# A change to a kernel

A Trainium2 kernel in raw Bass. Each change is traced through the code before it is run; then its result is given, and at the end why.

## The inputs

From the reference program:

~~~python
D_MODEL = 1024
BATCH = 1
SEQ = 256
DEPTH = 2
MIX_WIDTH = D_MODEL
GM_HEADS = 4
GM_WIDTH = MIX_WIDTH // 2
GM_HEAD_DIM = GM_WIDTH // GM_HEADS
GM_CHUNK = 128
GLA_HEADS = 4
GLA_WIDTH = MIX_WIDTH - GM_WIDTH
GLA_DV = GLA_WIDTH // GLA_HEADS
GLA_KEY_WIDTH = GLA_WIDTH // 2
GLA_DK = GLA_KEY_WIDTH // GLA_HEADS
GLA_GATE_RANK = 16
GLA_TAU = 16.0
GLA_CHUNK = 64
IN_COLS = 2 * GM_WIDTH + 2 * GLA_KEY_WIDTH + 2 * GLA_WIDTH + GLA_GATE_RANK
D_FF = 2816
N_EXPERTS = 8
TOP_K = 2
D_FF_EXPERT = 3584
N_DENSE = (DEPTH + 1) // 2
N_MOE = DEPTH // 2
LN_EPS = 1e-5
RMS_EPS = 1e-6
DEEPNORM_ALPHA = (2 * DEPTH) ** 0.25
DEEPNORM_BETA = (8 * DEPTH) ** -0.25
GRID_W = 64
HEAD_DIM = 64
A_HEADS = 8
A_KV_HEADS = 2
B_HEADS = 8
B_KV_HEADS = 2
C_HEADS = D_MODEL // HEAD_DIM
Q_BLOCK = 128
WINDOW = 128
NA_KH = 8
NA_KW = 16
MEM_TOKENS = 256
MEM_HEADS = 4
MEM_HEAD_DIM = D_MODEL // MEM_HEADS
D_FF_2 = 256 * ((8 * D_MODEL // 3 + 255) // 256)
ROPE_THETA = 10000.0
N_ODD = DEPTH // 2
def setup_inputs(seed=0):
    out = dict(first_inputs(seed))
    for name, value in second_inputs(seed + 1).items():
        if name != "x":
            out[name + "_2"] = value
    return out
def setup_inputs(seed=0):
    import zlib
    import numpy as np
    out = dict(_drawn_inputs(seed))
    spreads = {}
    factors = {'gm_ln_b': 8.0,
     'gla_ba': 4.957,
     'ab_q_gain_2': 8.0,
     'ab_k_gain_2': 8.0,
     'ab_sink_2': 8.0,
     'c_rpb_2': 8.0}
    for name, (base, spread) in spreads.items():
        noise = np.random.default_rng([zlib.crc32(name.encode()), seed]).standard_normal(out[name].shape)
        drawn = base * np.exp(spread * noise) if base else spread * noise
        out[name] = __import__('jax').numpy.asarray(drawn.astype(out[name].dtype))
    for name, factor in factors.items():
        out[name] = (out[name] * factor).astype(out[name].dtype)
    return out
~~~

## The kernel

This version passes the check below. Parts that the changes do not touch are left out, as marked.

~~~python
import numpy as np
import concourse.bass as bass
from concourse import mybir
P = 128
F32 = mybir.dt.float32
F32R = mybir.dt.float32r
ALU = mybir.AluOpType
ACT = mybir.ActivationFunctionType
AX = mybir.AxisListType
T = 256
TT = T // P
D = 1024
# ... lines 13 to 24 left out
HD = 64
H2 = HD // 2
GRID_W, NA_KH, NA_KW = 64, 8, 16
ROWS = T // GRID_W
C_HEADS = D // HD
MEM_HEADS = 4
BIAS_ROWS = ROWS + 2
# ... lines 32 to 43 left out
PAIRS = [(i, i + 1) for i in range(0, C_HEADS, 2)]
# ... lines 45 to 47 left out
def build_constants():
    cols = []
    def add(name, a):
        a = np.asarray(a, np.float32).reshape(P, -1)
# ... lines 52 to 54 left out
    eye = np.eye(P, dtype=np.float32)
    add("identity", eye)
    q = np.arange(T).reshape(TT, P).T[:, :, None]
    add("window", np.where(np.abs(q - np.arange(T)) <= WINDOW, 0.0, NEG) * HD ** 0.5)
    w = np.arange(P)[:, None] % GRID_W
    first = np.clip(w - NA_KW // 2, 0, GRID_W - NA_KW)
    k = np.arange(GRID_W)[None]
    add("neighbours", np.where((k >= first) & (k < first + NA_KW), 0.0, NEG)[:, ::-1] * HD ** 0.5)
    t = np.arange(T)
    def angles(pos, dim):
        inv = np.float32(10000.0) ** (-np.arange(0, dim, 2, dtype=np.float32) / np.float32(dim))
        return pos.astype(np.float32)[:, None] * inv[None].astype(np.float32)
    ang_2d = np.concatenate([angles(t // GRID_W, HD // 2), angles(t % GRID_W, HD // 2)], axis=-1)
    for name, ang in (("2d", ang_2d), ("1d", angles(t, HD))):
        for f, both in (("cos", (np.cos(ang), np.cos(ang))), ("sin", (-np.sin(ang), np.sin(ang)))):
            add(f"{f}_{name}", np.concatenate(both, axis=-1).reshape(TT, P, HD).transpose(1, 0, 2))
    add("scan_keep", np.tile((np.arange(2 * T) % GLA_CHUNK != 0).astype(np.float32), (P, 1)))
    add("slot_number", np.tile(np.arange(SLOTS), (P, 1)))
    e = np.arange(N_EXP)
    add("earlier_expert", np.tile((e[None, :] < e[:, None]).astype(np.float32).reshape(1, -1), (P, 1)))
    return np.concatenate(cols, axis=1)
CONST_ARRAY = build_constants()
class Steps:
    def __init__(self, nc, name, counted, by=1):
# ... lines 79 to 82 left out
        self.by = by
# ... lines 84 to 91 left out
    def at(self, *key):
        if self.known:
            return self.sem, self.known[key]
        return self.sem, 1
# ... lines 96 to 99 left out
    def wait_ge(self, sem, value):
        if self.passed.get(sem, 0) < value:
            self.passed[sem] = value
            self.eng.wait_ge(sem, value)
class Program:
    def __init__(self, nc, a, out, counted):
# ... lines 106 to 121 left out
        self.small_landed = {st: self.steps(f"small_landed{st}", 16) for st in (0, 2, 3, 6, 9, 10)}
# ... lines 123 to 127 left out
    def steps(self, name, by=1):
        self.all_steps[name] = made = Steps(self.nc, name, self.counted, by)
        return made
    def landings(self, name):
        return [[self.steps(f"slot{i}{part}_{name}", 16) for part in ("", "h")] for i in range(RING)]
    def place_memory(self):
        nc = self.nc
        base = (nc.sbuf_base + 31) // 32 * 32
        at = [base]
        def put(name, shape, dt=F32):
            words = int(np.prod(shape[1:]))
# ... lines 139 to 204 left out
        def overlay(items):
            o = arena
            made, offset = {}, {}
            for name, shape, dt, same_as in items:
                words = int(np.prod(shape[1:]))
# ... lines 210 to 232 left out
        self.qkv, at_qkv = overlay([
# ... lines 234 to 236 left out
            ("bias", [P, C_HEADS, BIAS_ROWS, GRID_W], F32, None), ("p2", [P, TT, T], F32, None),
# ... lines 238 to 249 left out
        self.mem_row, self.mem_hi, self.mem_lo = (
            over(name, [P, *shape], dt, at_qkv["bias"] + i * D * TT * 4)
# ... lines 252 to 260 left out
    def plan_slots(self):
        a = self.a
        alpha = float(np.float32(ALPHA))
# ... lines 264 to 275 left out
        for st, stage in enumerate(self.stages):
# ... lines 277 to 306 left out
        self.ring.square_blocks(st, [(w, c, kh) for w, c in blocks for kh in range(2)]
                                + [(wo, c, kh) for kh in range(2) for c in (0, 512)])
# ... lines 309 to 317 left out
class Ring:
# ... lines 319 to 321 left out
        self.slot, self.before = {}, {}
# ... lines 323 to 325 left out
    def square_blocks(self, st, blocks):
        for n, (w, col, kh) in enumerate(blocks):
            src = w[kh * 512:(kh + 1) * 512, col:col + 512].rearrange("(k p) n -> p k n", p=P)
            self.add((st, n), [("whole", src)])
# ... lines 330 to 351 left out
    def expert_chunks(self, st, times=1):
        a = self.p.a
        def up(q):
            e, col = q // NQ % N_EXP, q % NQ * FE
            for kq in range(4):
                self.add((st, "up", q, kq),
                         [(part, w[0][e][kq * 256:(kq + 1) * 256, col:col + FE].rearrange("(k p) n -> p k n", p=P))
                          for part, w in (("wide_gate", a["exp_w_gate"]), ("wide_up", a["exp_w_up"]))])
# ... lines 360 to 373 left out
    def place(self, mixers, halves, slots=range(RING)):
# ... lines 375 to 379 left out
        def come():
# ... lines 381 to 383 left out
            elif what[0] in halves:
                i, part = self.slot[what]
                half_free.append((i, part, ("used", what)))
# ... lines 387 to 395 left out
        for name in self.names:
            if name[0] in halves:
# ... lines 398 to 403 left out
                i, part, self.before[name] = half_free.pop(0)
                self.slot[name] = (i, part)
# ... lines 406 to 417 left out
    def where(self, name):
        i = self.slot[name]
        if isinstance(i, tuple):
            i, part = i
            return (self.p.raw, self.p.raw_hi)[part][i], self.landed[i][part]
        return self.p.raw[i], self.landed[i][0]
    def fetch(self, *names):
        p = self.p
        for name in names:
# ... lines 427 to 437 left out
            for view, src in self.load[name]:
                p.nc.sync.dma_start(views[view], src).then_inc(*landed.step((name, view)))
# ... lines 440 to 472 left out
def pe_turn_block(p, src, bank, *key):
    nc = p.nc
    for k in range(4):
        mm = nc.tensor.transpose(p.bank[bank][:, k * P:(k + 1) * P], src[:, k * P:(k + 1) * P], p.const("identity"))
# ... lines 477 to 488 left out
def pe_rows_block(p, st, n, tt, bank, hi, lo, name, x=False, between=None):
# ... lines 490 to 505 left out
def pe_transposed(p, st, n, banks, hi, lo, name):
    for kh in range(2):
        slot = (st, n + kh)
        w_hi, w_lo = p.ring.ready(slot)
        for b in range(2):
            for m in (2 * b, 2 * b + 1):
                for k in range(4):
                    kk = kh * 4 + k
                    w = slice(k * 512 + m * P, k * 512 + (m + 1) * P)
# ... lines 515 to 520 left out
def pe_transposed_part(p, st, n, b, bank, hi, lo, name, kh, m):
    slot = (st, n + kh)
    w_hi, w_lo = p.ring.ready(slot)
    for k in range(4):
        kk = kh * 4 + k
        w = slice(k * 512 + m * P, k * 512 + (m + 1) * P)
# ... lines 527 to 549 left out
def pe_out_projection(p, st, n, hi, lo, early=False):
# ... lines 551 to 554 left out
    if following == "mem":
        p.pe.wait_ge(*p.small_landed[st + 1].at("mem"))
# ... lines 557 to 597 left out
def pe_ffn_down(p, st, k, q, tt):
# ... lines 599 to 601 left out
    for j in range(2):
        for half in range(2):
            cols = slice(j * D + half * 512, j * D + (half + 1) * 512)
# ... lines 605 to 612 left out
def pe_tile_up(p, st, k, q, j, kh):
# ... lines 614 to 617 left out
    for m in range(2):
        for k4 in range(4):
            kk = kh * 4 + k4
            w = slice(k4 * 512 + m * FC + j * P, k4 * 512 + m * FC + (j + 1) * P)
# ... lines 622 to 630 left out
def pe_tile_down(p, st, k, q, j):
# ... lines 632 to 634 left out
    for tt in range(TT):
        for half in range(2):
            cols = slice(j * D + half * 512, j * D + (half + 1) * 512)
# ... lines 638 to 643 left out
def pe_ffn(p, st):
    order = ffn_order()
    for k, (q, part) in enumerate(order):
# ... lines 647 to 649 left out
        up(p, st, k, q, part, 0)
# ... lines 651 to 654 left out
        up(p, st, k, q, part, 1)
# ... lines 656 to 663 left out
def pe_gla(p, st, layer):
# ... lines 665 to 680 left out
    pe.wait_ge(*p.small_landed[st].at("gm_b"))
# ... lines 682 to 690 left out
    for jt in range(TT):
        for dt in range(2):
            out = p.bank[2 * jt + dt][:, :].rearrange("p (h i) -> p h i", h=2)
            for c in range(2 * jt, NCH):
                i = slice(c * GLA_CHUNK, (c + 1) * GLA_CHUNK)
# ... lines 696 to 711 left out
    def turn_cat(half, banks):
        for tt in range(TT):
            pe.wait_ge(*p.v.at("cat", st, half, tt))
            src = g["silu_g"] if half else g["u"]
            pe_turn_block(p, src[:, tt, :], banks[tt], "cat_turned", st, half, tt)
# ... lines 717 to 782 left out
def pe_attention(p, st, heads, items, prob, pT, meanwhile):
    m = len(items)
    pe_scores(p, st, heads, items[0])
    for j in range(m + 2):
# ... lines 787 to 792 left out
        for part in meanwhile.get(j, ()):
            part()
# ... lines 795 to 871 left out
def pe_router(p, st):
# ... lines 873 to 875 left out
    for tt in range(TT):
        if tt:
            pe_turn_rows(p, st - 1, 1)
        tokens = slice(tt * P, (tt + 1) * P)
# ... lines 880 to 910 left out
def pe_gather_two(p, group, part):
# ... lines 912 to 914 left out
    if part:
# ... lines 916 to 918 left out
    for n in range(4):
        k = part * 4 + n
# ... lines 921 to 924 left out
    mm.then_inc(*p.t.step(("gathered", first, part)))
# ... lines 926 to 951 left out
def pe_expert_turn(p, q):
# ... lines 953 to 957 left out
    for j in range(3):
        src = p.h[0][:, j * P:(j + 1) * P] if j < 2 else p.h[1][:, 0:P]
        mm = nc.tensor.transpose(p.bank[6][:, j * P:(j + 1) * P], src, p.const("identity"))
    mm.then_inc(*p.t.step(("h_turned", q)))
def pe_pair_down(p, st, q, frees=False):
# ... lines 963 to 979 left out
def pe_four_down(p, st, q, frees=True):
# ... lines 981 to 1006 left out
def pe_scatter(p, e, count):
# ... lines 1008 to 1012 left out
    for half in range(2):
        pe.wait_ge(*p.v.at("y_lo", e, half))
        for tt in range(TT):
            b, cols = SCATTER_BANK[tt, half], slice(half * 512, (half + 1) * 512)
# ... lines 1017 to 1042 left out
    pe_four_down(p, st, last, frees=False)
    pe_pair_down(p, st, last, frees=True)
    pe_scatter(p, count - 1, count)
def act_high_and(p, dst, src, *key):
    p.nc.scalar.activation(dst, src, ACT.Copy).then_inc(*p.s.step(key))
# ... lines 1048 to 1093 left out
def act_gla(p, st, layer):
# ... lines 1095 to 1112 left out
    act.wait_ge(*p.small_landed[st].at("gm_b"))
# ... lines 1114 to 1124 left out
    nc.scalar.activation(g["tmp_a"][:, :, :], g["tmp_a"][:, :, :], ACT.Ln, bias=1.0).then_inc(*p.s.step(("ln_z", st)))
# ... lines 1126 to 1139 left out
    for jt in range(TT):
        for dt in range(2):
            i = slice(jt * P, T)
            src = p.bank[2 * jt + dt][:, :].rearrange("p (h i) -> p h i", h=2)
            nc.scalar.activation(g["scoresT"][:, jt, 2 * dt:2 * dt + 2, i], src[:, :, i], ACT.Copy).then_inc(
# ... lines 1145 to 1164 left out
def act_attention(p, st, heads, items, prob, pT, cat_hi, meanwhile):
    act, nc = p.act, p.nc
    m = len(items)
    for j in range(m + 2):
        for i in items[j] if j < m else ():
            hd, P_ = heads[i], prob[i % PROB]
            act.wait_ge(*p.v.at("biased", st, i))
            for qt in range(TT):
                made = nc.scalar.activation(P_[:, qt, :], P_[:, qt, :], ACT.Exp, bias=p.att_stats[:, i, 0, qt:qt + 1],
                                            scale=-1.0, accum_out=p.att_stats[:, i, 1, qt:qt + 1])
            made.then_inc(*p.s.step(("soft", st, i)))
            if hd["sink"] is not None:
                nc.scalar.activation(p.att_stats[:, i, 2, :], p.att_stats[:, i, 0, :], ACT.Exp, bias=hd["sink"]).then_inc(
# ... lines 1178 to 1298 left out
def act_router_high(p, st):
    p.act.wait_ge(*p.small_landed[st].at("router"))
    act_high_and(p, p.router_hi[:, :, :], p.router_raw[:, :, :], "router_hi")
def act_router(p, st):
# ... lines 1303 to 1306 left out
    for n in range(4):
        cols = slice(n % 2 * 512, (n % 2 + 1) * 512)
# ... lines 1309 to 1315 left out
def act_expert_rows(p, group, part, into=None):
# ... lines 1317 to 1325 left out
    p.act.wait_ge(*p.t.at("gathered", group[0], part))
    for i, e in enumerate(group):
        for b in range(2):
            at = part * 4 + 2 * b
# ... lines 1330 to 1332 left out
        made.then_inc(*p.s.step(("xe", e, part)))
def act_experts(p, st, count, ahead=None):
# ... lines 1335 to 1344 left out
    def y_high(e):
        if e:
            act.wait_ge(*p.t.at("scattered", e - 1, 1, 1))
        for half in range(2):
            cols = slice(half * 512, (half + 1) * 512)
# ... lines 1350 to 1386 left out
def dve_low(p, dst, src, high, *key):
    p.nc.vector.tensor_tensor(dst, src, high.bitcast(F32), ALU.subtract).then_inc(*p.v.step(key))
def dve_x(p, st, tt):
    for half in range(2):
        n = 2 * tt + half
        at = slice(half * 4, half * 4 + 4), slice(tt * P, (tt + 1) * P)
# ... lines 1393 to 1417 left out
def dve_norm(p, st, tt):
    dve, nc = p.dve, p.nc
    dve.wait_ge(*p.gain_landed.at("bias", st))
    for half in range(2):
        cols = slice(half * 512, (half + 1) * 512)
# ... lines 1423 to 1463 left out
def dve_gla(p, st, layer):
# ... lines 1465 to 1524 left out
    for dt in range(2):
        for hh in range(2):
            part = slice(hh * HD, (hh + 1) * HD)
            nc.vector.scalar_tensor_tensor(
                out=g["q_heads"][part, dt, hh, :], in0=p.bank[0][part, dt * T:(dt + 1) * T],
                scalar=GLA_DK ** -0.5, in1=exp_b[part, dt, :], op0=ALU.mult, op1=ALU.mult)
# ... lines 1531 to 1537 left out
    for c in range(NCH):
        cs = slice(c * GLA_CHUNK, (c + 1) * GLA_CHUNK)
# ... lines 1540 to 1549 left out
    for tt in range(TT):
        for h in range(GM_HEADS):
            cols = slice(h * P, (h + 1) * P)
# ... lines 1553 to 1563 left out
    def cat(half):
        for tt in range(TT):
            for h in range(GLA_HEADS):
                cols = slice(h * P, (h + 1) * P)
# ... lines 1568 to 1612 left out
def dve_attention(p, st, heads, items, scale, prob, cat_hi, cat_lo, meanwhile):
    dve, nc = p.dve, p.nc
    m = len(items)
    for j in range(m + 3):
        for i in items[j] if j < m else ():
# ... lines 1618 to 1623 left out
            for qt in range(TT):
                bias = hd["bias"](qt)
                rows = lambda ap: ap.rearrange("p (m w) -> p m w", w=bias.shape[2])
                made = nc.vector.tensor_tensor_reduce(
                    out=rows(prob[i % PROB][:, qt, :]), in0=rows(p.bank[4 + i % 2][:, qt * T:(qt + 1) * T]), in1=bias,
# ... lines 1629 to 1651 left out
def dve_ab(p, st):
# ... lines 1653 to 1672 left out
    def rotate(kind, tt):
# ... lines 1674 to 1679 left out
        else:
            dve.wait_ge(*p.v.at("rms_scaled", st, tt))
            dve.wait_ge(*p.g.at("gained", st))
            for part, (h0, h1) in enumerate(((0, 8), (8, NH))):
                made = turn(0, tt, h0, h1, p.gained[:, part, 0, tt, :], p.gained[:, part, 1, tt, :])
# ... lines 1685 to 1804 left out
def dve_experts(p, st, count, first=0, ahead=None, between=None):
    dve, nc = p.dve, p.nc
    def add(e, halves=range(TT)):
# ... lines 1808 to 1810 left out
        for tt in halves:
            for half in range(2):
                part = p.rows[:, tt, half * 512:(half + 1) * 512]
# ... lines 1814 to 1816 left out
                nc.vector.scalar_tensor_tensor(out=part, in0=p.bank[SCATTER_BANK[tt, half]][:, :],
                                               scalar=p.gates[:, tt, e % N_EXP:e % N_EXP + 1], in1=part,
# ... lines 1819 to 1830 left out
    def y_low(e):
        for half in range(2):
            cols = slice(half * 512, (half + 1) * 512)
# ... lines 1834 to 1865 left out
def pool_load(p, landed, name, dst, src):
    p.nc.gpsimd.dma_start(dst, src).then_inc(*landed.step((name,)))
def pool_start(p):
# ... lines 1869 to 1874 left out
    pool_load(p, p.rows_landed, "gm_bs", p.params[0:8, :], a["gm_bs"].rearrange("l h t -> (l h) t"))
    pool_load(p, p.rows_landed, "gla_ba", p.params[8:12, :], a["gla_ba"].rearrange("l (k p) -> (l k) p", p=P))
    pool_load(p, p.rows_landed, "sink", p.sink[:, :], a["ab_sink_2"][0].partition_broadcast(P))
    pool_load(p, p.rows_landed, "q_gain", p.gains[:, 0, :], a["ab_q_gain_2"][0].partition_broadcast(P))
    pool_load(p, p.rows_landed, "k_gain", p.gains[:, 1, :], a["ab_k_gain_2"][0].partition_broadcast(P))
def pool_gain(p, st):
    pool, (gain, bias) = p.pool, p.stages[st][2:4]
    if st:
        pool.wait_ge(*p.v.at("rows", st - 1, 1, 1))
    if p.stages[st][0] == "moe":
        pool.wait_ge(*p.t.at("four_up", NQ * N_EXP - 1))
    for i, (name, src) in enumerate((("gain", gain), ("bias", bias))):
        p.nc.gpsimd.dma_start(p.gain[:, i, :], src.partition_broadcast(P)).then_inc(*p.gain_landed.step((name, st)))
def pool_power(p, x, half, *key):
    p.nc.gpsimd.tensor_tensor(x, x, half, ALU.pow).then_inc(*p.g.step(key))
def pool_rstd(p, st, tt):
    p.pool.wait_ge(*p.v.at("eps_added", st, tt))
    pool_power(p, p.rstd[:, tt:tt + 1], p.minus_half[:, 0:1], "rstd", st, tt)
def pool_gla_loads(p, st, layer):
    a, g, small = p.a, p.gla, p.small_landed[st]
    if st:
        p.pool.wait_ge(*p.t.at("acc", st - 1, 1, 1))
    pool_load(p, small, "a_raw", g["a_raw"][:, :, :], a["w_in"][layer][:, 2560:2576].rearrange("(k p) n -> p k n", p=P))
    pool_load(p, small, "wa2", g["wa2"][:, :], a["gla_wa2"][layer])
    pool_load(p, small, "ws", g["ws"][:, :, :], a["gm_ws"][layer].rearrange("h t s -> t h s"))
    pool_load(p, small, "gm_g", g["gm_g"][:, :], a["gm_ln_g"][layer].partition_broadcast(P))
    pool_load(p, small, "gm_b", g["gm_b"][:, :], a["gm_ln_b"][layer].partition_broadcast(P))
def pool_gla(p, st, layer):
    pool, nc, a, g = p.pool, p.nc, p.a, p.gla
    small = p.small_landed[st]
    nc.gpsimd.memset(g["k_for_chunk"][:, :, :, :], 0.0).then_inc(*p.g.step(("k_zero", st)))
    nc.gpsimd.memset(g["q_heads"][:, :, :, :], 0.0).then_inc(*p.g.step(("q_zero", st)))
    pool.wait_ge(*small.at("gm_b"))
    nc.gpsimd.affine_select(out=g["ws"][:, :, :], in_=g["ws"][:, :, :], compare_op=ALU.is_ge, fill=0.0, base=0,
                            pattern=[[0, GM_HEADS], [-1, P]], channel_multiplier=1).then_inc(*p.g.step(("ws_masked", st)))
    pool.wait_ge(*p.const_landed.at("consts"))
    pool.wait_ge(*p.v.at("v_eps_added", st, 0))
    pool.wait_ge(*p.v.at("v_eps_added", st, 1))
    pool_power(p, p.inv[:, 0:8], p.minus_half[:, 0:8], "v_rstd", st)
    pool.wait_ge(*p.v.at("v_centred", st))
    for tt in range(TT):
        nc.gpsimd.tensor_tensor(g["vg"][:, tt, :], g["vg"][:, tt, :], g["gm_g"][:, :], ALU.mult).then_inc(
            *p.g.step(("v_gained", st, tt)))
        pool.wait_ge(*p.g.at("v_gained", st, tt))
        nc.gpsimd.tensor_tensor(g["vg"][:, tt, :], g["vg"][:, tt, :], g["gm_b"][:, :], ALU.add).then_inc(
            *p.g.step(("v_normed", st, tt)))
    for jt in range(TT):
        sT = g["scoresT"][:, jt, :, jt * P:(jt + 1) * P]
        pool.wait_ge(*p.s.at("scores", st, jt, 1))
        nc.gpsimd.affine_select(out=sT, in_=sT, compare_op=ALU.is_ge, fill=0.0, base=0,
                                pattern=[[0, GLA_HEADS], [1, P]], channel_multiplier=-1).then_inc(
            *p.g.step(("scores_masked", st, jt)))
    pool.wait_ge(*p.t.at("ws_turned", st))
    pool_load(p, p.norm_g_landed, st, g["norm_g"][:, :], a["gla_norm_g"][layer].partition_broadcast(P))
    pool.wait_ge(*p.norm_g_landed.at(st))
    for tt in range(TT):
        if tt:
            pool.wait_ge(*p.v.at("o_mean_square", st))
            pool_power(p, p.inv[:, 0:8], p.minus_half[:, 0:8], "o_rstd", st)
        pool.wait_ge(*p.s.at("silu_g", st, tt))
        nc.gpsimd.tensor_tensor(g["silu_g"][:, tt, :], g["silu_g"][:, tt, :], g["norm_g"][:, :], ALU.mult).then_inc(
            *p.g.step(("gate_gained", st, tt)))
def pool_router(p, st):
    pool, nc = p.pool, p.nc
    pool.wait_ge(*p.t.at("cat_turned", st - 1, 1, 1))
    pool_load(p, p.small_landed[st], "router", p.router_raw[:, :, :], p.a["router_w"][0].rearrange("(k p) e -> p k e", p=P))
    nc.gpsimd.memset(p.before_me[:, :, :], 1.0).then_inc(*p.g.step(("before_me_ones",)))
    pool.wait_ge(*p.g.at("before_me_ones"))
    strict = p.before_me[:, 0, :]
    nc.gpsimd.affine_select(out=strict, in_=strict, compare_op=ALU.is_gt, fill=0.0, base=0, pattern=[[1, P]],
                            channel_multiplier=-1).then_inc(*p.g.step(("before_me",)))
def pool_ab(p, st):
    pool, nc, gained = p.pool, p.nc, p.gained
    pool.wait_ge(*p.t.at("acc", st - 1, 1, 1))
    pool.wait_ge(*p.rows_landed.at("k_gain"))
    nc.gpsimd.tensor_scalar(p.minus_sink[:, :], p.sink[:, :], -1.0, None, ALU.mult).then_inc(*p.g.step(("minus_sink", st)))
    halves = lambda ap: ap.rearrange("p t (m d) -> p t m d", m=2)
    for part in range(2):
        gain = p.gains[:, part, :].unsqueeze(1).to_broadcast([P, TT, HD])
        cos, sin = (p.const(f"{f}_2d").rearrange("p (t d) -> p t d", t=TT) for f in ("cos", "sin"))
        nc.gpsimd.tensor_tensor(gained[:, part, 0, :, :], cos, gain, ALU.mult)
        made = nc.gpsimd.tensor_tensor(halves(gained[:, part, 1, :, :]), halves(sin), halves(gain)[:, :, ::-1, :], ALU.mult)
    made.then_inc(*p.g.step(("gained", st)))
    for tt in range(TT):
        pool.wait_ge(*p.v.at("mean_square", st, tt))
# ... lines 1960 to 1973 stand in the diff
        pool.wait_ge(*p.g.at("wide_bias", st, h))
        nc.gpsimd.tensor_tensor(
            view, view, p.const("neighbours").unsqueeze(1).to_broadcast([P, BIAS_ROWS, GRID_W]), ALU.add).then_inc(
            *p.g.step(("bias", st, h)))
def pool_mem(p, st):
    last = MIX_LAST[p.stages[st - 1][0]]
    p.pool.wait_ge(*p.t.at("weighed", st - 1, last))
    pool_load(p, p.small_landed[st], "mem", p.mem_row[:, :, :], p.a["mem_2"][0].rearrange("(t p) d -> p t d", p=P))
MIX_LAST = {"ab": 15, "c": 15, "mem": 3}
def ab_heads(p, st):
    g = p.ab
    window = p.const("window").rearrange("p (q k) -> p q k", q=TT)
    no_bias = lambda qt: p.zero[:, 0:1].unsqueeze(1).to_broadcast([P, 1, T])
    heads = []
    for kind in range(2):
        for h in range(8):
            rows = slice((h % 2) * HD, (h % 2 + 1) * HD)
            kv, tile = h // 4, kind * 4 + h // 2
            at = kind * 768 + 640 + kv * HD
            heads.append(dict(
                terms=[(g["qT"][rows, tile, :], g["kT"][rows, kind * 2 + kv, :])],
                v=lambda kt, j, at=at: g["proj"][:, kt, at:at + HD],
                bias=(lambda qt: window[:, qt, :].unsqueeze(1)) if kind else no_bias, bias_ready=("minus_sink", st),
                sink=p.sink[:, h:h + 1] if kind else None, minus_sink=p.minus_sink[:, h:h + 1],
                out=(tile % 2, rows, 1), flush=(tile, 1) if h % 2 else None,
                ready=[("heads_turned", st, kind, h // 2 if kind else 5)]))
    return heads
def c_heads(p, st):
    g = p.qkv
    heads = []
    for h in range(C_HEADS):
        rows = slice((h % 2) * HD, (h % 2 + 1) * HD)
        heads.append(dict(
            terms=[(g["qT"][rows, h // 2, :], g["kT"][rows, h // 2, :])],
            v=lambda kt, j, h=h: g["v_att"][:, kt, h * HD:(h + 1) * HD],
            bias=lambda qt, h=h: g["bias"][:, h, 2 - 2 * qt:2 - 2 * qt + ROWS, ::-1],
            bias_ready=("bias", st, h), sink=None, out=((h // 2) % 2, rows, 1),
            flush=(h // 2, 1) if h % 2 else None,
            ready=[("v_att", st, 1, 1)] + [(which, st, h // 8, 1 if h < 8 else h // 4 % 2) for which in ("qT", "kT")]))
    return heads
def mem_heads(p, st):
    g = p.qkv
    dm = D // MEM_HEADS
    no_bias = lambda qt: p.zero[:, 0:1].unsqueeze(1).to_broadcast([P, 1, T])
    return [dict(
        terms=[(g["qT"][:, 2 * h + j, :], g["kT"][:, 2 * h + j, :]) for j in range(2)],
        v=lambda kt, j, h=h: g["v_att"][:, kt, h * dm + j * P:h * dm + (j + 1) * P],
        bias=no_bias, bias_ready=("zero",), sink=None, out=(h % 2, slice(0, P), 2), flush=(2 * h, 2),
        ready=[("kT", st, 1, 1), ("v_att", st, 1, 1), ("qT", st, h // 2, h % 2)]) for h in range(MEM_HEADS)]
def tensor_program(p, stages):
    for st in stages:
        kind, which = p.stages[st][:2]
        if kind == "gla":
            pe_gla(p, st, which)
        elif kind == "ab":
            pe_ab(p, st)
        elif kind == "c":
            pe_c(p, st)
        elif kind == "mem":
            pe_mem(p, st)
        else:
            pe_ffn(p, st)
def scalar_program(p, stages):
    for st in stages:
        kind, which = p.stages[st][:2]
        if kind == "gla":
            act_gla(p, st, which)
        elif kind == "ab":
            act_ab(p, st)
        elif kind == "c":
            act_c(p, st)
        elif kind == "mem":
            act_mem(p, st)
        else:
            act_ffn(p, st)
def vector_program(p, stages):
    for st in stages:
        kind, which = p.stages[st][:2]
        if kind == "gla":
            dve_gla(p, st, which)
        elif kind == "ab":
# ... lines 2055 to 2062 left out
    for st in stages:
        kind, which = p.stages[st][:2]
# ... lines 2065 to 2081 left out
def sync_store(p, st):
    sp, nc = p.sp, p.nc
    for tt in range(TT):
        for half in range(2):
            sp.wait_ge(*p.v.at("rows", st, tt, half))
            cols = slice(half * 512, (half + 1) * 512)
# ... lines 2088 to 2102 left out
    again.expert_chunks(st, times=2)
# ... lines 2104 to 2121 left out
        pe_gather(p, 0)
        pe_experts(p, st, 2 * N_EXP)
        act_expert_rows(p, [0], 0)
        act_experts(p, st, 2 * N_EXP)
        dve_experts(p, st, 2 * N_EXP, first=1)
        for q in queues:
            q.wait_ge(*p.v.at("added", 2 * N_EXP - 1, 1, 1))
        dve_pick(p, 2 * N_EXP, 1)
        pe_gather(p, 2 * N_EXP)
        act_expert_rows(p, [2 * N_EXP], 0, into=0)
        back.fetch(*held)
        for q in queues:
            q.wait_ge(*p.s.at("xe", 2 * N_EXP, 1))
            for name in held:
                q.wait_ge(*back.where(name)[1].at(name, back.load[name][-1][0]))
    p.t, p.s, p.v, p.ring = kept
    for q, was in zip(queues, passed):
        q.passed = was
def build_program(nc, args, out, counted):
    p = Program(nc, args, out, counted)
    moe = [st for st, stage in enumerate(p.stages) if stage[0] == "moe"][0]
    before, behind = range(0, moe), range(moe + 1, len(p.stages))
    early = p.ring.names.index(p.first_loads[moe][0]) + 2 * RING
    names = p.ring.names
    eye = CONST["identity"][1]
    x = lambda tt: nc.sync.dma_start(p.rows[:, tt, :], args["x"][0, tt * P:(tt + 1) * P, :]).then_inc(*p.x_landed[tt].step(("x",)))
    x(0)
    nc.sync.dma_start(p.consts[:, 0:eye], args["consts"][:, 0:eye]).then_inc(*p.identity_landed.step(("identity",)))
    p.ring.fetch(names[0])
    x(1)
    p.ring.fetch(*names[1:4])
    nc.sync.dma_start(p.consts[:, eye:], args["consts"][:, eye:]).then_inc(*p.const_landed.step(("consts",)))
    p.ring.fetch(*names[4:early])
    pe_start(p)
    tensor_program(p, before)
    pe_router(p, moe)
    act_x(p, 0, 0)
    act_ahead(p, 0, 0, 1)
    act_x(p, 0, 1)
    act_ahead(p, 0, 1, AHEAD)
    scalar_program(p, before)
    act_router(p, moe)
    dve_x(p, 0, 0)
    dve_ahead(p, 0, 0, 1)
    dve_x(p, 0, 1)
    dve_ahead(p, 0, 1, AHEAD)
    vector_program(p, before)
    dve_router(p, moe)
    pool_start(p)
    p.pool.wait_ge(*p.landed[p.ring.slot[names[2]]][0].at(names[2], "whole"))
    pool_gla_loads(p, 0, 0)
    pool_gain(p, 0)
    gpsimd_program(p, before)
    p.pe.wait_ge(*p.s.at("copied", 3))
    experts_again(p, moe)
    p.ring.fetch(*p.ring.names[early:])
    sync_store(p, len(p.stages) - 1)
    pe_experts(p, moe, N_EXP)
    pe_turn_rows(p, moe, 0)
    tensor_program(p, behind)
    act_experts(p, moe, N_EXP, lambda: act_ahead(p, moe + 1, 0, 1))
    act_ahead(p, moe + 1, 1, 2)
    act_x(p, moe + 1, 0)
    act_ahead(p, moe + 1, 2, AHEAD)
    scalar_program(p, behind)
    dve_experts(p, moe, N_EXP, ahead=lambda: dve_ahead(p, moe + 1, 0, 1), between=lambda: dve_rows(p, moe, 0))
    dve_x(p, moe + 1, 0)
    dve_ahead(p, moe + 1, 1, 2)
    dve_ahead(p, moe + 1, 2, 3)
    dve_rows(p, moe, 1)
    dve_ahead(p, moe + 1, 3, AHEAD)
    vector_program(p, behind)
    pool_gain(p, moe)
    pool_rstd(p, moe, 0)
    pool_rstd(p, moe, 1)
    pool_gain(p, moe + 1)
    gpsimd_program(p, behind)
    return {name: made.made for name, made in p.all_steps.items()}
_INS = ["x", "w_in", "gm_ws", "gm_bs", "gm_ln_g", "gm_ln_b", "gla_wa2", "gla_ba", "gla_norm_g", "w_out", "ln_mix_g",
        "ln_mix_b", "ffn_w_gate", "ffn_w_up", "ffn_w_down", "router_w", "exp_w_gate", "exp_w_up", "exp_w_down",
# ... lines 2202 to 2207 stand in the diff
    arrays = {}
    for name in _INS + ["consts"]:
# ... lines 2210 to 2216 stand in the diff
    counted = {}
    for _ in range(2):
        nc = _bacc.Bacc("TRN2", target_bir_lowering=False, num_devices=1)
        args = {}
        for name in _INS + ["consts"]:
            a = arrays[f"in_{name}_dram"]
            args[name] = nc.dram_tensor(f"in_{name}_dram", a.shape, mybir.dt.from_np(a.dtype), kind="ExternalInput").ap()
        out = nc.dram_tensor("out_dram", (1, T, D), F32, kind="ExternalOutput").ap()
        counted = build_program(nc, args, out, counted)
    r = _run(nc, [arrays], core_ids=[0])
    return r.results[0]["out_dram"]
~~~

## The check

Each version is built for the chip and then run in the instruction-level simulator with its race detector on. The run must end, and the outputs must be finite and agree with the reference within bounds. A version can fail by a data race, a semaphore race, a deadlock, NaN or inf, wrong values, a read of memory that it has not written, or a refusal by the build. The simulator fills memory that was never written with NaN and refuses most reads of bytes that still belong to an earlier tile. The race detector takes semaphore waits and drains, with what follows from them, as order. Queue order serves between TensorE's matmuls and transposes, except in the row-tile case below; on another engine it does not order a compute instruction's write after an earlier compute instruction's read, whatever the distance. It also counts as data races, when nothing orders them, two engines on one PSUM bank and 32-partition quadrant, reads included; two matmuls from different row tiles of one tiling mode into one bank and quadrant; and two Pool instructions in which different Q7 cores both read or both write the same 16 partitions, the cores being counted from each operand's start partition. A wait on an engine's compute instruction covers its earlier compute instructions. Most reads of SBUF or PSUM bytes last written under another tensor's name are refused, padding included.

## Change 1, to the kernel above

~~~diff
--- before.py
+++ after.py
@@ -1960,14 +1960,8 @@
         pool_power(p, p.inv[:, tt * NH:(tt + 1) * NH], p.minus_half[:, 0:NH], "head_rstd", st, tt)
 def pool_c(p, st):
     pool, nc, bias = p.pool, p.nc, p.qkv["bias"]
-    rpb = p.a["c_rpb_2"]
-    n_dr, n_dc = 2 * NA_KH - 1, 2 * NA_KW - 1
-    for ro in range(2):
-        for h in range(C_HEADS):
-            off = h * n_dr * n_dc + (NA_KH - 1 - 2 - ro) * n_dc + NA_KW - GRID_W
-            src = bass.AP(rpb.tensor, off, [[1, GRID_W], [n_dc, BIAS_ROWS], [1, GRID_W]])
-            pool_load(p, p.small_landed[st], ("bias", ro, h), bias[ro * GRID_W:(ro + 1) * GRID_W, h, :, :], src)
-    pool.wait_ge(*p.small_landed[st].at(("bias", 1, C_HEADS - 1)))
+    pool_load(p, p.small_landed[st], "bias", bias[:, :, :, :], p.a["c_rpb_2"][:, :, :, :])
+    pool.wait_ge(*p.small_landed[st].at("bias"))
     for h in range(C_HEADS):
         view = bias[:, h, :, :]
         nc.gpsimd.tensor_scalar(view, view, HD ** 0.5, None, ALU.mult).then_inc(*p.g.step(("wide_bias", st, h)))
@@ -2202,6 +2196,11 @@
         "ln_ffn_g", "ln_ffn_b", "mem_2", "ln_g_2", "ln_b_2", "ffn_w_gate_2", "ffn_w_up_2", "ffn_w_down_2",
         "ab_w_in_2", "ab_w_out_2", "ab_q_gain_2", "ab_k_gain_2", "ab_sink_2", "c_w_in_2", "c_w_out_2", "c_rpb_2",
         "mem_w_q_2", "mem_w_kv_2", "mem_w_o_2"]
+def bias_by_query(rpb):
+    n_dr, n_dc = 2 * NA_KH - 1, 2 * NA_KW - 1
+    i = lambda n, axis: np.arange(n).reshape([-1 if a == axis else 1 for a in range(5)])
+    at = ((i(C_HEADS, 2) * n_dr + NA_KH - 1 - 2 - i(2, 0) + i(BIAS_ROWS, 3)) * n_dc + NA_KW - GRID_W + i(GRID_W, 1) + i(GRID_W, 4))
+    return np.ascontiguousarray(rpb[..., ::-1].reshape(-1)[at].reshape(P, C_HEADS, BIAS_ROWS, GRID_W))
 def kernel(**inputs):
     import concourse.bacc as _bacc
     from concourse.bass_utils import run_bass_kernel_spmd as _run
@@ -2210,7 +2209,7 @@
         if name == "consts":
             a = CONST_ARRAY
         elif name == "c_rpb_2":
-            a = np.ascontiguousarray(np.asarray(inputs[name])[..., ::-1])
+            a = bias_by_query(np.asarray(inputs[name]))
         else:
             a = np.ascontiguousarray(inputs[name])
         arrays[f"in_{name}_dram"] = a
~~~

### Trace

1. The diff by hunk.
 - Hunk 1, `pool_c`: 32 Pool-issued loads (2 values of `ro` by 16 heads) into `p.qkv["bias"]` become one load of the whole tensor. The key on `small_landed[st]` changes from `("bias", ro, h)` to `"bias"`, and the one wait changes with it.
 - Hunk 2: new host function `bias_by_query`, giving an array of shape (128, 16, 6, 64).
 - Hunk 3, `kernel`: `c_rpb_2` is now passed through that function, so the DRAM tensor gets the new shape.

2. Old values first. With NA_KH = 8, NA_KW = 16 and GRID_W = 64, `n_dr` = 15 and `n_dc` = 31. `off` = h·465 + (5 − ro)·31 − 48. Pattern `[[1, GRID_W], [n_dc, BIAS_ROWS], [1, GRID_W]]` gives partition ro·64 + w, row r, column k the flat element off + w + 31r + k of the reversed table. BIAS_ROWS = ROWS + 2 = 256/64 + 2 = 6.

3. New values. `at` = ((h·15 + 8 − 1 − 2 − ro + r)·31 + 16 − 64 + w + k). Expanded, this is h·465 + (5 − ro)·31 + 31r − 48 + w + k, identical to step 2. Three places by hand:
 - ro=0, w=0, h=0, r=0, k=0: old 155 − 48 = 107; new 5·31 − 48 = 107.
 - ro=1, w=10, h=7, r=3, k=20: old 3255 + 124 − 48 + 10 + 93 + 20 = 3454; new (105 + 5 − 1 + 3)·31 − 48 + 30 = 3472 − 18 = 3454.
 - ro=0, w=63, h=15, r=5, k=63: old 6975 + 155 − 48 + 63 + 155 + 63 = 7363; new (225 + 10)·31 − 48 + 126 = 7363.

4. Could an index leave the table, or go negative and wrap in numpy? The minimum is at ro=1, the rest zero: 124 − 48 = 76. The maximum is 7363, below 16·15·31 = 7440. All indices are inside.

5. Do the axes land where the tile wants them? `i(n, axis)` reshapes to five dims with −1 at `axis`: ro on 0, w on 1, h on 2, r on 3, k on 4. Broadcasting gives (2, 64, 16, 6, 64). `reshape(P, C_HEADS, BIAS_ROWS, GRID_W)` merges the first two, so the partition is ro·64 + w. The old destination was `bias[ro * GRID_W:(ro + 1) * GRID_W, h, :, :]`, the same partition. Element order inside a partition is h, r, k, as in `("bias", [P, C_HEADS, BIAS_ROWS, GRID_W], F32, None)`.

6. Is the reversal applied once? The old host line made `[..., ::-1]` contiguous; the new one writes `rpb[..., ::-1].reshape(-1)`, which numpy flattens in logical order, hence the same flat array. The old replacement site no longer reverses separately. The later `::-1` in `c_heads` and the reversed "neighbours" constant are untouched, so mask and bias still pair up.

7. DRAM declaration: `nc.dram_tensor(..., a.shape, mybir.dt.from_np(a.dtype), ...)` takes (128, 16, 6, 64) from the array in `arrays`. Fancy indexing keeps the dtype. `p.a["c_rpb_2"][:, :, :, :]` has four dims, equal to the destination's. The printed lines show no other reader of this input.

8. Is the DMA legal? It is Pool-issued HBM to SBUF with no cast, accumulate or transpose. The partition comes from dim 0 alone, stepping one row; the inner dims (steps 384, 64, 1) stay in the partition. The row is 16·6·64·4 = 24576 bytes, contiguous on both sides. If the inner dims are merged this is a few large runs per partition. Left unmerged it would be 128·96 = 12288 runs of 256 bytes, exactly as many as the old 32·64·6 = 12288. So the total descriptor load does not rise, though one instruction now carries it. The Trainium skill's "Debugging Trainium Hangs" page warns of too many descriptors for the Pool carveout; contiguous rows are the simple pattern that avoids it. No printed line shows a limit being hit.

9. Semaphore. `pool_load` does `landed.step((name,))`, giving key `("bias",)`; `at("bias")` forms `("bias",)` from `*key`. The keys agree, as with `"gm_b"`. The first build pass has nothing known and returns 1; the second takes the recorded value. With one load it is 16, where the old total was 512. Can another increment meet this wait? `small_landed` is one `Steps` per stage; the router and mem loads name their own stages' entries, and `gain_landed` is a different object although it also uses "bias". The wait for 16 of the only DMA on it is the full count, which the skill's DMA page gives as all data landed.

10. Does anything lose order from the removed loads? No wait stood between them, so the first old load was issued at the same queue point as the new one, and the union of old destinations is all 128 partitions by 16 heads. Whatever freed the arena bytes had to cover that same whole region. `gpsimd_program`'s body is left out and is not guessed at; the diff does not touch it.

11. Consumers. After the wait, head 0's `tensor_scalar(view, view, HD ** 0.5, ...)` reads landed bytes; heads 7 and 15 likewise, since the single load covers them all. Then `pool.wait_ge(*p.g.at("wide_bias", st, h))` precedes the add of "neighbours", which steps `("bias", st, h)`; `c_heads` names it as `bias_ready`. This chain is unchanged. `mem_row` overlays "bias", but `pool_mem` waits for `("weighed", st - 1, 15)` before writing there, which still follows the bias reads.

12. Unwritten bytes: the 6144 words of every partition are all written by the one DMA, so neither NaN nor a foreign tile's bytes are read. SBUF sizes do not change.

13. Weighing. Values are index-for-index equal, key and wait match, and the footprint and queue place are the same. The riskiest new access is the single whole-tensor load being read by head 0's scaling; `pool.wait_ge(*p.small_landed[st].at("bias"))` closes it. What remains is some builder limit on a four-dim transfer, which contiguity makes unlikely. The forecast is a pass.

Verdict before the run: it passes the check (chance of passing: 94 in 100).

### Result

The version passed the check. It also gave the right result on a Trainium2 chip.

## Why change 1 passed

A near version failed with a semaphore race:

~~~text
SemaphoreRace: Pool (I-35419) waits for semaphore $133 small_landed9 >= 16, which can be met by Pool (I-35414) (incremented it to 16) and also by Pool (I-35417) (incremented it to 64): on hardware the wait may pass after either.
~~~

From that version to this one:

~~~diff
--- before.py
+++ after.py
@@ -1961,9 +1961,7 @@
 def pool_c(p, st):
     pool, nc, bias = p.pool, p.nc, p.qkv["bias"]
-    for part in range(4):
-        hs = slice(part * 4, part * 4 + 4)
-        pool_load(p, p.small_landed[st], ("bias", part), bias[:, hs, :, :], p.a["c_rpb_2"][:, hs, :, :])
+    pool_load(p, p.small_landed[st], "bias", bias[:, :, :, :], p.a["c_rpb_2"][:, :, :, :])
+    pool.wait_ge(*p.small_landed[st].at("bias"))
     for h in range(C_HEADS):
-        pool.wait_ge(*p.small_landed[st].at(("bias", h // 4)))
         view = bias[:, h, :, :]
         nc.gpsimd.tensor_scalar(view, view, HD ** 0.5, None, ALU.mult).then_inc(*p.g.step(("wide_bias", st, h)))
~~~

The easiest place to break was the landing wait. All `small_landed` loads of this stage count on one semaphore, so while several issued with no wait between them are in flight together only a wait for their full total names particular bytes. Here `pool_load(p, p.small_landed[st], "bias", ...)` is the only load shown on it, and `pool.wait_ge(*p.small_landed[st].at("bias"))` asks for its whole 16.

The near version issued four loads back to back on that semaphore, totalling 64, and then waited with `at(("bias", h // 4))`. The message quotes the first such wait, `small_landed9 >= 16`, which I-35414 can meet by reaching 16 and I-35417 by reaching 64. The DMA engines finish independently, so 16 does not show that heads 0 to 3 have landed. The rule is in the message and on the Trainium skill's DMA page: two DMAs in flight on one semaphore can fill each other's count. The 32-load kernel was protected by waiting only for its last key, the full 512.

The values hold because `at` in `bias_by_query` gives h·465 + (5 − ro)·31 + 31r − 48 + w + k, the old access pattern's index, and its reshape puts ro·64 + w on the partition. This version was right on a chip; the near version's chip behaviour was not run.

The trace in hindsight. The forecast was right. Step 9 decided it: one load, one wait, the full count of 16; steps 3 to 6 settle the values. The recounts agree: 107, 3454, 7363, the range 76 to 7363 below 7440, 24576 bytes per row, and 12288 runs on either form if left unmerged.



Step 10 rests on the left-out body of `gpsimd_program` and on unseen protection of the arena. Step 9's "only DMA on it" rested on printed lines; the near message supports it, since four loads end at 64. The doubt in steps 8 and 13 about a builder limit on the large transfer is settled by the pass and the chip run.

To carry over. When several DMA loads on one semaphore are merged or split, check that each wait asks for the full total of the loads in flight on it that were issued with no wait between them. When the layout moves to the host, compare the flat index and the partition order at first, middle and last elements.
